# A change to a kernel

A Trainium2 kernel in Tile. Each change is traced through the code before it is run; then its result is given, and at the end why.

## The inputs

From the reference program:

~~~python
D_MODEL = 1024
BATCH = 1
SEQ = 1024
DEPTH = 1
SSM_D_INNER = D_MODEL
SSM_HEAD_DIM = 64
SSM_HEADS = SSM_D_INNER // SSM_HEAD_DIM
SSM_GROUPS = 4
SSM_D_STATE = 128
SSM_CONV = 4
SSM_CHUNK = 128
SSM_CONV_DIM = SSM_D_INNER + 2 * SSM_GROUPS * SSM_D_STATE
SB_HEAD_DIM = 128
SB_HEADS = 4
SB_QBLK = 128
NSA_HEAD_DIM = 64
NSA_Q_HEADS = 8
NSA_KV_HEADS = 2
CMP_STRIDE = 16
CMP_LEN = 2 * CMP_STRIDE
SEL_BLOCK = 64
N_SEL = 8
WINDOW = 512
NSA_QBLK = 32
D_FF = 11 * D_MODEL // 4
FFN_CONV = 3
NORM_EPS = 1e-6
NEG = -1e30
BIG = 1e30
IN_SPLIT_SIZES = (SSM_D_INNER, SSM_CONV_DIM, SSM_HEADS, 3 * SB_HEADS * SB_HEAD_DIM,
                  NSA_Q_HEADS * NSA_HEAD_DIM, 6 * NSA_KV_HEADS * NSA_HEAD_DIM, 3 * NSA_Q_HEADS, 3 * D_MODEL)
D_IN = sum(IN_SPLIT_SIZES)
kernel_name = "hybrid_ssd_stickbreak_nsa_block"
~~~

The reference program's inputs, by name, type and shape:

~~~text
x: float32 [1, 1024, 1024]
pre_mix_norm: float32 [1, 1024]
w_in: float32 [1, 1024, 9000]
ssm_conv_w: float32 [1, 4, 2048]
ssm_conv_b: float32 [1, 2048]
ssm_dt_bias: float32 [1, 16]
ssm_a_log: float32 [1, 16]
ssm_d: float32 [1, 16]
ssm_norm: float32 [1, 1024]
cmp_pos_k: float32 [1, 32, 64]
cmp_w1_k: float32 [1, 2048, 64]
cmp_w2_k: float32 [1, 64, 64]
cmp_pos_v: float32 [1, 32, 64]
cmp_w1_v: float32 [1, 2048, 64]
cmp_w2_v: float32 [1, 64, 64]
w_br_ssm: float32 [1, 1024, 1024]
w_br_sb: float32 [1, 512, 1024]
w_br_nsa: float32 [1, 512, 1024]
w_out: float32 [1, 1024, 1024]
post_mix_norm: float32 [1, 1024]
pre_ffn_norm: float32 [1, 1024]
ffn_w_up: float32 [1, 1024, 5632]
ffn_conv_w: float32 [1, 3, 5632]
ffn_conv_b: float32 [1, 5632]
ffn_w_down: float32 [1, 2816, 1024]
post_ffn_norm: float32 [1, 1024]
~~~

## The kernel

This version passes the check below. Parts that the changes do not touch are left out, as marked.

~~~python
import itertools
from contextlib import ExitStack
import numpy as np
import concourse.bass as bass
import concourse.tile as tile
from concourse import mybir
from concourse._compat import with_exitstack
F32 = mybir.dt.float32
R32 = mybir.dt.float32r
BF = mybir.dt.bfloat16
AF = mybir.ActivationFunctionType
OP = mybir.AluOpType
AX = mybir.AxisListType.X
PSUM = bass.MemoryType.PSUM
DRAM = bass.MemoryType.DRAM
T = 1024
DM = 1024
EPS = 1e-6
NEG = -1e30
NFF = 22
HEADS_G = 4
SB_SCALE = 128.0 ** -0.5
PV_PRE, PV_FFN, PV_SSM, PV_D, PV_CW, PV_CB, PV_FW, PV_FB, PV_PM, PV_PF = np.cumsum(
    [0, 8, 8, 8, 8, 64, 16, 132, 44, 8]).tolist()
PV_N = PV_PF + 8
C_ID, C_TI, C_MD, C_ME, C_TS, C_NT, C_SM = [128 * i for i in range(7)]
C_N = 8 * 128
SWAP = 32, 127
# ... lines 29 to 74 left out
def layout(a):
    def units(w, cols, width=128):
        w = w[:, cols]
        k = w.shape[0] // 128
        u = w.shape[1] // width
        return np.ascontiguousarray(
            w.reshape(k, 128, u, width).transpose(2, 1, 0, 3).reshape(u, 128, k * width))
    def per_channel(v):
        v = v.reshape(-1, v.shape[-1] // 128, 128) if v.ndim > 1 else v.reshape(1, -1, 128)
        return v.transpose(2, 1, 0).reshape(128, -1)
# ... lines 85 to 89 left out
    XB, SB, NQ, NK, NG, MG, DT = 1024, 3088, 4624, 5136, 5904, 5928, 3072
# ... lines 91 to 120 left out
    out.update(
        xT=np.ascontiguousarray(x.T), wfm=wfm, pv=np.ascontiguousarray(pv),
        hv=np.ascontiguousarray(np.stack([g["ssm_dt_bias"], g["ssm_a_log"]])),
        pos=np.ascontiguousarray(np.tile(np.stack([g["cmp_pos_k"], g["cmp_pos_v"]]).transpose(2, 0, 1), (2, 1, 1))
                                 .reshape(128, 64)),
        w1=np.ascontiguousarray(np.stack([g["cmp_w1_k"], g["cmp_w1_v"]]).reshape(2, 16, 2, 64, 64)
                                .transpose(0, 2, 3, 1, 4).reshape(2, 128, 1024)),
        w2=np.ascontiguousarray(np.stack([g["cmp_w2_k"], g["cmp_w2_v"]])),
        wb_ssm=units(g["w_br_ssm"], ar(DM)), wb_sb=units(g["w_br_sb"], ar(DM)),
        wb_nsa=units(g["w_br_nsa"], ar(DM)), wo=units(g["w_out"], ar(DM)),
        wup=units(up, fch), **{f"wdn{i}": d for i, d in enumerate(dns)},
        **{f"wds{i}": d for i, d in enumerate(dns7)})
    return out
TM_CHUNKS = [(0, 256), (256, 512), (512, 768), (768, 1064)]
DOWN7 = [6, 10, 14, 18]
DOWN = [(0, 2), (2, 4)]
LAST = [(0, 512), (512, 768), (768, 1024)]
START_GATES = 1
N_GATES = 12
SB_GATES = (12, 14, 16, 18, 22, 24)
SB_LATE = 24
NSA_FILL = (2, 0)
NSA_SLOTS = 9
NSA_LAG = 3
NSA_EARLY = 32
NSA_LEAD = 0
NSA_SWITCH = (10, 1)
MM_LAG = 3
SB_FILL = (2.2, 2.2, 2.2, 2)
SSD_AT = (0, 1, 8, 9)
X_BUFS = 36
W_BUFS = (3, 4, 4)
U_BUFS = 4
U0_BUFS = 6
U1_BUFS = 2
SNAPS = 6
OSQ = 6
ORDER7 = (1, 2, 6, 7, 5, 4, 3)
N_FIRST = 4
SB_SLO = 1
SB_WLO = 0
O_POOL = (0, 2)
H_POOL = (0, 1, 3, 5)
T_POOL = (range(8), (0, 1, 2))
T_AT = 3
@with_exitstack
def trunk(ctx: ExitStack, tc: tile.TileContext, A: dict, outT: bass.AP, dbg=None):
    nc = tc.nc
    act = nc.scalar.activation
    V, P = nc.vector, nc.gpsimd
    in_order = [False]
    def pe(f):
        def g(*a, **k):
            i = f(*a, **k)
            return tc.keep_in_program_order(i) if in_order[0] else i
        return g
    mm, tr = pe(nc.tensor.matmul), pe(nc.tensor.transpose)
    def fl(ap):
        return ap.bitcast(F32)
    cp = ctx.enter_context(tc.tile_pool(name="const", reuse_waits="tile", bufs=1))
    dram = ctx.enter_context(tc.tile_pool(name="scratch", reuse_waits="tile", bufs=1, space=DRAM))
    wp = ctx.enter_context(tc.tile_pool(name="w", reuse_waits="tile", bufs=1))
    TABLE = "natural_log_exp_and_others"
    nc.scalar.preload_act_table_set(TABLE)
    tab = cp.tile([128, C_N], F32, name="tab")
    pv = cp.tile([128, PV_N], F32, name="pv")
    ones = cp.tile([128, 128], F32, name="ones")
    V.memset(ones, 1.0)
    eps = cp.tile([128, 1], F32, name="eps")
    V.memset(eps, EPS)
    ident = tab[:, C_ID:C_ID + 128]
    tri_i = tab[:, C_TI:C_TI + 128]
    rtab = cp.tile([128, 256], R32, name="rtab")
    tri_s_r, neg_tri_r = [rtab[:, 128 * i:128 * (i + 1)] for i in range(2)]
    sb_mask = tab[:, C_SM:C_SM + 256]
    def rsqrt_mean(r, v, ps, n):
        act(r, ps, AF.Ln, scale=1.0 / n, bias=eps)
        V.tensor_scalar(v, ps, 1.0 / n, EPS, op0=OP.mult, op1=OP.add)
        act(r, r, AF.Exp, scale=-0.5)
        V.tensor_tensor(v, v, r, op=OP.mult)
        V.scalar_tensor_tensor(v, v, -0.5, r, op0=OP.mult, op1=OP.mult)
        V.scalar_tensor_tensor(r, v, 1.5, r, op0=OP.add, op1=OP.mult)
    def sigmoid(dst, src):
        act(dst, src, AF.Exp, scale=-1.0)
        act(dst, dst, AF.Ln, bias=1.0)
        act(dst, dst, AF.Exp, scale=-1.0)
    def pvc(base, i, n=1):
        return pv[:, base + i:base + i + n]
    scr = {}
    def scratch(name, shape):
        scr[name] = dram.tile(shape, F32, name=name, tag=name)
        return scr[name]
# ... lines 213 to 217 left out
    def load_w(src, n, tiles=None, raw=None):
        if raw is None:
            raw = wp.tile([128, n], F32, name="wraw", bufs=2)
        nc.sync.dma_start(raw, src)
        hi, lo = tiles or (wp.tile([128, n], R32, name="whi", bufs=2), wp.tile([128, n], R32, name="wlo", bufs=2))
        act(hi, raw, AF.Copy)
        (V if tiles else P).tensor_tensor(lo, raw, fl(hi), op=OP.subtract)
        return hi, lo
    def fm_unit(pool, w, rhs, nk, halves=(0, 1)):
        hi, lo = w
        out = []
        for h in halves:
            ps = pool.tile([128, 512], F32, name="dense", tag="dense")
            for k in range(nk):
                s = slice(k * 128, (k + 1) * 128)
                for a, b in ((hi, 0), (hi, 1), (lo, 0)):
                    mm(ps, a[:, s], rhs(k, h)[b], start=k == 0 and a is hi and b == 0, stop=k == nk - 1 and a is lo)
            out.append(ps)
        return out
    def half_unit(pool, w, rhs, nk, h, out):
        ps = pool.tile([128, 512], F32, name="dense", tag="dense")
        out.append(ps)
        hi, lo = w
        for k in range(nk):
            s = slice(k * 128, (k + 1) * 128)
            for a, b in ((hi, 0), (hi, 1), (lo, 0)):
                mm(ps, a[:, s], rhs(k, h)[b], start=k == 0 and a is hi and b == 0, stop=k == nk - 1 and a is lo)
            yield
    def hs(h):
        return slice(h * 512, (h + 1) * 512)
    def conv(o, h, ps, taps, bias, halo):
        n = len(taps) - 1
        act(o, ps, AF.Identity, bias=bias, scale=taps[0])
        if h == 0:
            V.tensor_copy(halo[:, :n], ps[:, 512 - n:])
        for d in range(1, n + 1):
            V.scalar_tensor_tensor(o[:, d:], ps[:, :512 - d], taps[d], o[:, d:], op0=OP.mult, op1=OP.add)
            if h == 1:
                V.scalar_tensor_tensor(o[:, :d], halo[:, n - d:n], taps[d], o[:, :d], op0=OP.mult, op1=OP.add)
    st1 = ctx.enter_context(ExitStack())
    hx = ExitStack()
    hp = hx.enter_context(tc.tile_pool(name="hT", reuse_waits="tile", bufs=1))
    h_hi = hp.tile([128, 8, T], R32, name="h_hi")
    h_lo = hp.tile([128, 8, T], R32, name="h_lo")
    psd = st1.enter_context(tc.tile_pool(name="psd", reuse_waits="tile", bufs=2, space=PSUM))
    psa = st1.enter_context(tc.tile_pool(name="psa", reuse_waits="tile", bufs=1, space=PSUM))
    def h_rhs(k, h):
        s = slice(h * 512, (h + 1) * 512)
        return h_hi[:, k, s], h_lo[:, k, s]
    PS_BUFS = dict(s=2, t=2, o=1, b=1)
    def ps_(tag, dt=F32):
        return psa.tile([128, 512], dt, name="ps_" + tag, tag=tag, bufs=PS_BUFS[tag])
    def ps_s():
        return ps_("s")
    def ps_t():
        return ps_("t")
    def ps_o():
        return ps_("o")
    def ps_b(dt=F32):
        return ps_("b", dt)
    def ps_tb():
        return ps_("t", BF)
    early = ExitStack()
    xp = early.enter_context(tc.tile_pool(name="xt", side="right", reuse_waits="tile", bufs=1))
    def x_t(dt=R32):
        return xp.tile([128, 512], dt, name="x", bufs=X_BUFS)
    start = ExitStack()
    tmw = start.enter_context(tc.tile_pool(name="tm_w", side="right", reuse_waits="tile", bufs=1))
    n1 = ExitStack()
    n1p = n1.enter_context(tc.tile_pool(name="n1", side="right", reuse_waits="tile", bufs=1))
    def tm_part(ci, p, eng, tmw):
        n = 2 * (TM_CHUNKS[ci][1] - TM_CHUNKS[ci][0])
        raw = tmw.tile([128, 592], F32, name="traw", bufs=2)[:, :n]
        nc.sync.dma_start(raw, A[f"wtm{ci}"][p])
        hi = tmw.tile([128, 592], R32, name="thi", bufs=4)[:, :n]
        lo = tmw.tile([128, 592], R32, name="tlo", bufs=4)[:, :n]
        act(hi, raw, AF.Copy)
        eng.tensor_tensor(lo, raw, fl(hi), op=OP.subtract)
        return hi, lo
    def load_tm(ci, pool):
        return [tm_part(ci, p, P, pool) for p in range(4)]
    def tm_products(ps, ci, ws, t, k):
        n = TM_CHUNKS[ci][1] - TM_CHUNKS[ci][0]
        hi, lo = ws[k // 2]
        s = slice((k % 2) * n, (k % 2 + 1) * n)
        ts = slice(t * 128, (t + 1) * 128)
        for m, (a, b) in enumerate(((h_hi, hi), (h_hi, lo), (h_lo, hi))):
            mm(ps[:, :n], a[:, k, ts], b[:, s], start=k == 0 and m == 0, stop=k == 7 and m == 2)
# ... lines 306 to 318 left out
    def first_half(h, tiles):
        ss = n1p.tile([128, 512], F32, name="ss", bufs=2)
        for k in range(8):
# ... lines 322 to 326 left out
            else:
                sq = n1p.tile([128, 512], F32, name="sq", bufs=2)
                act(sq, x, AF.Square)
                V.tensor_tensor(ss, ss, sq, op=OP.add)
        for n in range(0, 4, len(tiles[0])):
            pss = [f() for f in tiles[n // len(tiles[0])]]
            for k in range(8):
                for m, ps in enumerate(pss):
                    tm_products(ps, 0, tm0, 4 * h + n + m, k)
            yield pss
        yield ss
    def ps_d():
        return psd.tile([128, 512], F32, name="dense", tag="dense")
    def norm(h, ss):
# ... lines 341 to 343 left out
        rt, v, rq = [n1p.tile([128, 4], F32, name=f"r{n}", bufs=2) for n in "tvq"]
        rsqrt_mean(rt, v, ps[:, 0:4], DM)
        V.tensor_scalar(rq, rt, 0.125, None, op0=OP.mult)
        rb = n1p.tile([128, 4, 128], F32, name="rb")
# ... lines 348 to 352 left out
    def q_out(ci, t, ps, scale):
        q = tmw.tile([128, 256], F32, name="q_out", bufs=2)
        act(q, ps[:, :256], AF.Copy, scale=scale)
        nc.scalar.dma_start(q_d[ci, t], q)
    def normalise(h, r):
        for k in range(8):
            x = xs[h][k]
            V.scalar_tensor_tensor(x, x, pvc(PV_PRE, k), r, op0=OP.mult, op1=OP.mult)
            act(h_hi[:, k, hs(h)], x, AF.Copy)
            (P if k % 2 else V).tensor_tensor(h_lo[:, k, hs(h)], x, fl(h_hi[:, k, hs(h)]), op=OP.subtract)
    for h, tiles in ((0, [[ps_s, ps_s, ps_t, ps_t]]), (1, [[ps_o, ps_d], [ps_s, ps_s]])):
        *pss, ss = first_half(h, tiles)
        rq, r = norm(h, ss)
        for n, ps in enumerate(itertools.chain(*pss)):
            q_out(0, 4 * h + n, ps, rq[:, n:n + 1])
        normalise(h, r)
    n1.close()
    def token_major(ci, ws, evict):
        for t in range(8):
            ps = (ps_t, ps_s)[t % 2]()
            for k in range(8):
                tm_products(ps, ci, ws, t, k)
            evict(t, ps)
    token_major(1, load_tm(1, tmw), lambda t, ps: q_out(1, t, ps, 0.125))
    start.close()
    U_CMP, U_SB, U_SSM, U_GATE = 0, 2, 14, 38
    def unit_steps(u, evict):
        w = load_w(A["wfm"][u], 1024)
        for h in range(2):
            ps, = fm_unit(psd, w, h_rhs, 8, halves=(h,))
            evict(h, ps)
            yield
    def fine_steps(u, evict):
        w = load_w(A["wfm"][u], 1024)
        for h in range(2):
            out = []
            yield from half_unit(psd, w, h_rhs, 8, h, out)
            evict(h, out[0])
    class Fill:
        def __init__(self, *gens):
            self.g = itertools.chain(*gens)
        def take(self, n):
            for _ in itertools.islice(self.g, n):
                pass
        def rest(self):
            for _ in self.g:
                pass
    turn = [0]
    def weights7(wx, src0, src1, n):
        raws = []
        for m, src in enumerate((src0, src1)):
            raw = (wx if turn[0] % 3 == 2 else wp).tile([128, 1024], F32, name="wraw", bufs=1 + (turn[0] % 3 < 2))[:, :2 * n]
            turn[0] += 1
            nc.sync.dma_start(raw, src)
            raws.append(raw)
        a11, a12, a21, a22 = [r[:, s] for r in raws for s in (slice(0, n), slice(n, 2 * n))]
        whi, wlo = [wp.tile([128, 1024], R32, name=f"w{x}", bufs=2)[:, :2 * n] for x in ("hi", "lo")]
        ahi, alo = [wx.tile([128, 512], R32, name=f"a{x}", bufs=1)[:, :n] for x in ("hi", "lo")]
        act(whi, raws[0], AF.Copy)
        P.tensor_tensor(wlo, raws[0], fl(whi), op=OP.subtract)
        f31, f24 = [wx.tile([128, 1024], F32, name=f"uf{x}", bufs=1)[:, :2 * n] for x in range(2)]
        (h31, l31), (h24, l24) = [[wx.tile([128, 1024], R32, name=f"u{x}")[:, :2 * n] for x in ("hi", "lo")]
                                  for _ in range(2)]
        u3, u1, u2, u4 = [x[:, s] for x in (f31, f24) for s in (slice(0, n), slice(n, 2 * n))]
        P.tensor_tensor(u1, a21, a22, op=OP.add)
        P.tensor_tensor(u2, u1, a11, op=OP.add)
        P.tensor_tensor(u4, u2, a12, op=OP.add)
        act(h24, f24, AF.Copy)
        P.tensor_tensor(l24, f24, fl(h24), op=OP.subtract)
        P.tensor_tensor(u3, a11, a21, op=OP.add)
        act(h31, f31, AF.Copy)
        P.tensor_tensor(l31, f31, fl(h31), op=OP.subtract)
        act(ahi, a22, AF.Copy)
        P.tensor_tensor(alo, a22, fl(ahi), op=OP.subtract)
        lo, up = slice(0, n), slice(n, 2 * n)
        return {1: (whi[:, lo], wlo[:, lo]), 2: (whi[:, up], wlo[:, up]), 3: (h24[:, up], l24[:, up]),
                4: (ahi, alo), 5: (h31[:, up], l31[:, up]), 6: (h24[:, lo], l24[:, lo]), 7: (h31[:, lo], l31[:, lo])}
    def product(ps, w, rhs, q, first):
        hi, lo = w[q]
        for k, b in enumerate(rhs[q]):
            s = slice(k * 128, (k + 1) * 128)
            for n, (x, y) in enumerate(((hi, b[0]), (hi, b[1]), (lo, b[0]))):
                mm(ps, x[:, s], y, start=first and k == 0 and n == 0, stop=k == len(rhs[q]) - 1 and n == 2,
                   skip_group_check=True)
    def combos(b11, b12, b21, b22, eng):
        eng.tensor_tensor(b22, b12, b22, op=OP.subtract)
        eng.tensor_tensor(b12, b11, b12, op=OP.subtract)
        eng.tensor_tensor(b11, b22, b11, op=OP.subtract)
        eng.tensor_tensor(b21, b11, b21, op=OP.add)
    gp = hx.enter_context(tc.tile_pool(name="gp", reuse_waits="tile", bufs=2))
    def gates(j0, j1, steps=unit_steps):
        for j in range(j0, j1):
            def evict(h, ps):
                e = gp.tile([128, 512], F32, name="gate_e")
                sigmoid(e, ps)
                nc.sync.dma_start(g_d[j * 128:(j + 1) * 128, hs(h)], e)
            yield from steps(U_GATE + j, evict)
    s_d = scratch("s_d", [24 * 128, T])
    def ssm_units():
        wx = early.enter_context(tc.tile_pool(name="wx0", side="right", reuse_waits="tile", bufs=2))
        ev = early.enter_context(tc.tile_pool(name="ev", side="right", reuse_waits="tile", bufs=2))
# ... lines 454 to 467 left out
        Fill(gates(0, START_GATES)).rest()
        def snap(ps):
            t = x_t(F32)
            act(t, ps, AF.Copy)
            return t
        for q, m in itertools.product(range(4), (0, 2, 1)):
            u0 = 6 * q + 2 * m
            halos = [ev.tile([128, 4], F32, name="halo", bufs=4) for _ in range(2)]
            def evict(n, h, ps):
                o = ev.tile([128, 512], F32, name="o")
                if m < 2:
                    cu = q * 4 + 2 * m + n
                    conv(o, h, ps, [pvc(PV_CW, 4 * cu + 3 - d) for d in range(4)], pvc(PV_CB, cu), halos[n])
                act(o, o if m < 2 else ps, AF.Silu)
                nc.sync.dma_start(s_d[(u0 + n) * 128:(u0 + n + 1) * 128, hs(h)], o)
            w = weights7(wx, A["wfm"][U_SSM + u0], A["wfm"][U_SSM + u0 + 1], 512)
            x, y, z, v = ps_d(), ps_s(), ps_t(), (ps_o, ps_b)[m % 2]()
            product(x, w, rhs, 1, True)
            s1 = snap(x)
            product(y, w, rhs, 2, True)
            V.tensor_tensor(y, y, s1, op=OP.add)
            evict(0, 0, y)
            product(x, w, rhs, 6, False)
            s2 = snap(x)
            product(z, w, rhs, 7, True)
            product(x, w, rhs, 5, False)
            s3 = snap(x)
            product(v, w, rhs, 4, True)
            V.tensor_tensor(s2, z, s2, op=OP.subtract)
# ... lines 497 to 506 left out
    keep = both.enter_context(tc.tile_pool(name="keep", side="right", reuse_waits="tile", bufs=1))
    dte = keep.tile([128, 2, 8, 16], F32, name="dte")
    dta = keep.tile([128, 8, 16], F32, name="dta")
    nac = keep.tile([128, 8, 16], F32, name="nac")
    eac = keep.tile([128, 8, 16], F32, name="eac")
    eend = keep.tile([128, 8, 16], F32, name="eend")
    ac_d = scratch("ac_d", [2, 8, 16, 128])
    sel = keep.tile([16, 8], R32, name="sel")
    V.tensor_tensor(sel, ident[0:16, 0:8], ident[0:16, 8:16], op=OP.add)
    ident_b = keep.tile([128, 128], BF, name="ident_b")
    V.tensor_copy(ident_b, ident)
    mask_d = keep.tile([128, 128], BF, name="mask_d")
# ... lines 519 to 522 left out
    hd = both.enter_context(tc.tile_pool(name="sb_ssd", side="right", reuse_waits="tile", bufs=2))
    def row_t(n, dt=F32):
        return hd.tile([128, T], dt, name=f"row{n}")
    def ssm_rows(q, ns, row=row_t):
        for n in ns:
            r = row(n)
            nc.sync.dma_start(r, s_d[(6 * q + n) * 128:(6 * q + n + 1) * 128, :])
            ssm[q].append(r)
# ... lines 531 to 536 left out
    lop = st2.enter_context(tc.tile_pool(name="lo", reuse_waits="tile", bufs=1))
    third = both.enter_context(tc.tile_pool(name="third", side="right", reuse_waits="tile", bufs=2))
    def third_t(n, dt=F32):
        return third.tile([128, T], dt, name=f"third{n}")
    bt0 = both.enter_context(tc.tile_pool(name="br0", side="right", reuse_waits="tile", bufs=2))
# ... lines 542 to 547 left out
    def __init__(self, d):
        self.__dict__.update(d)
def nsa_stage(nc, tc, es, env):
    E = L(env)
    A, act, V, P, mm, tr, fl = E.A, E.act, E.V, E.P, E.mm, E.tr, E.fl
    ident, ps_s, ps_t, ps_o, ps_b, ps_tb = E.ident, E.ps_s, E.ps_t, E.ps_o, E.ps_b, E.ps_tb
    kp = es.enter_context(tc.tile_pool(name="nsa_k", reuse_waits="tile", bufs=1))
    V_hi = kp.tile([128, 8, 2, 2, 65], R32, name="V_hi")
    V_lo = kp.tile([128, 8, 2, 2, 65], R32, name="V_lo")
# ... lines 557 to 559 left out
    sg = kp.tile([128, 8, 24], F32, name="sg")
    KC = [kp.tile([128, 128], F32, name=f"KC{g}") for g in range(2)]
    VC = [kp.tile([128, 128], F32, name=f"VC{g}") for g in range(2)]
    qa = kp.tile([128, 8, 8, 3], F32, name="qa")
    nc.sync.dma_start(qa.rearrange("p a b c -> p (a b c)"), A["c_qa"])
    fa = kp.tile([128, 8, 2, 16], F32, name="fa")
    nc.sync.dma_start(fa.rearrange("p a b c -> p (a b c)"), A["c_fa"])
    some = kp.tile([128, 1], F32, name="some")
    nc.sync.dma_start(some, A["c_some"])
    ident_b, mask_d = E.ident_b, E.mask_d
    mask_e = kp.tile([128, 128], BF, name="mask_e")
    V.tensor_copy(mask_e, E.tab[:, C_ME:C_ME + 128])
    start = ExitStack()
    tmw = start.enter_context(tc.tile_pool(name="tm_w2", side="right", reuse_waits="tile", bufs=1))
    early = ExitStack()
    wk = early.enter_context(tc.tile_pool(name="nsa_w", side="right", reuse_waits="tile", bufs=1))
    ks_ = ExitStack()
    kt = ks_.enter_context(tc.tile_pool(name="nsa_kt", side="right", reuse_waits="tile", bufs=1))
    ktm = kt.tile([128, 8, 256], F32, name="ktm")
    dtr = wk.tile([128, 8, 40], F32, name="dtr")
    def ev_keys(t, ps):
        V.tensor_copy(ktm[:, t, :], ps[:, :256])
    def ev_values(t, ps):
        pv = ps[:, :256].rearrange("p (a g d) -> p a g d", a=2, g=2)
        act(V_hi[:, t, :, :, 0:64], pv, AF.Copy)
        V.tensor_tensor(V_lo[:, t, :, :, 0:64], pv, fl(V_hi[:, t, :, :, 0:64]), op=OP.subtract)
        V.tensor_copy(dtr[:, t, :], ps[:, 256:296])
    q_d = E.q_d
    ck_ = ExitStack()
    ck = ck_.enter_context(tc.tile_pool(name="cmp", reuse_waits="tile", bufs=1))
    pos = ck.tile([128, 2, 2, 8, 2], F32, name="pos")
    nc.sync.dma_start(pos.rearrange("p s b l q -> p (s b l q)"), A["pos"])
    half = [slice(0, 64), slice(64, 128)]
    for s in range(2):
        w1 = ck.tile([128, 16, 64], F32, name="w1", bufs=2)
        nc.sync.dma_start(w1.rearrange("p l o -> p (l o)"), A["w1"][s])
        w2 = ck.tile([64, 2, 64], F32, name="w2", bufs=2)
        for d in range(2):
            nc.sync.dma_start(w2[:, d, :], A["w2"][s])
        kk = [ck.tile([128, 8, 128], F32, name=f"kk{b}", bufs=1) for b in range(2)]
        def evict(h, ps):
            for b, g, q in itertools.product(range(2), range(2), range(2)):
                V.tensor_tensor(kk[b][half[q], :, g * 64 + h * 32:g * 64 + (h + 1) * 32],
                                ps[half[g]].rearrange("p (c l q) -> p q l c", l=8, q=2)[:, q],
                                pos[half[g], s, b, :, q, None].to_broadcast([64, 8, 32]), op=OP.add)
# ... lines 605 to 610 left out
        e = ck.tile([128, 64], F32, name="ce", bufs=2)
# ... lines 612 to 615 left out
        ht = ck.tile([64, 2, 2, 64], F32, name="ht", bufs=2)
# ... lines 617 to 632 left out
    kg = es.enter_context(tc.tile_pool(name="nsa_kg", reuse_waits="tile", bufs=1))
    K1 = [kg.tile([128, T], R32, name=f"K1_{a}") for a in range(2)]
    K2 = [kg.tile([128, T], R32, name=f"K2_{a}") for a in range(2)]
    kx_ = ExitStack()
    kx = kx_.enter_context(tc.tile_pool(name="nsa_kx", reuse_waits="tile", bufs=1))
    k_d = [E.dram.tile([192, T], F32, name=f"k_d{a}", tag=f"k_d{a}") for a in range(2)]
    for a in range(2):
        augf = kx.tile([128, T], F32, name="augf", bufs=1)
        nc.sync.dma_start(augf[64:128, :], A["c_aug"][a])
        V.tensor_copy(K1[a][64:128, :], augf[64:128, :])
    def keys(g):
        for a in range(2):
            k1, k2 = (K1[a], K2[a]) if g == 0 else (kx.tile([64, T], R32, name="k1"), kx.tile([128, T], R32, name="k2"))
            for c in range(2):
                p = ps_s()
                kd = kt.tile([128, 4, 2, 64], F32, name="kd", bufs=2)
# ... lines 649 to 659 left out
    def next_keys(a, c0, c1):
        nc.sync.dma_start(fl(K1[a][0:64, c0:c1]), k_d[a][0:64, c0:c1])
        nc.sync.dma_start(fl(K2[a][:, c0:c1]), k_d[a][64:192, c0:c1])
# ... lines 663 to 671 left out
    hv = wk.tile([128, 2, 16], F32, name="hv")
    nc.sync.dma_start(hv, bass.AP(tensor=A["hv"].tensor, offset=A["hv"].offset, ap=[[0, 128], [16, 2], [1, 16]]))
    dz = wk.tile([128, 8, 16], F32, name="dz")
    V.tensor_tensor(dz, dtr[:, :, 0:16], hv[:, 0:1, :].to_broadcast([128, 8, 16]), op=OP.add)
    da = wk.tile([128, 8, 16], F32, name="da")
# ... lines 677 to 680 left out
    ea = wk.tile([128, 16], F32, name="ea")
# ... lines 682 to 686 left out
    wk = es.enter_context(tc.tile_pool(name="nsa_q", reuse_waits="tile", bufs=2))
    def compressed(g, i):
        qs = wk.tile([128, 256], F32, name="q_in", bufs=3)
        nc.sync.dma_start(qs, q_d[g, i])
        qd = wk.tile([128, 4, 2, 64], F32, name="qd", bufs=2)
# ... lines 692 to 696 left out
        qT = wk.tile([128, 2, 128], F32, name="qT", bufs=1)
# ... lines 698 to 702 left out
        bias = wk.tile([128, 256], F32, name="cbias")
        nc.sync.dma_start(bias, A["c_bias"][g * 8 + i])
        p = wk.tile([128, 4, 64], F32, name="cp")
        pf = p.rearrange("p h n -> p (h n)")
        V.tensor_tensor(pf, ps, bias, op=OP.add)
        m4 = wk.tile([128, 8], F32, name="m4")
# ... lines 709 to 715 left out
        aug = wk.tile([128, 4, 32], BF, name="aug", bufs=3)
        P.memset(aug, 0.0)
        P.tensor_copy(aug[:, :, 0:3], qa[:, i, g * 4:(g + 1) * 4, :])
        if i >= 4:
            imp = wk.tile([128, 64], F32, name="imp")
            V.tensor_reduce(imp, p.rearrange("p h n -> p n h"), axis=AX, op=OP.add)
            im = wk.tile([128, 16], F32, name="im")
# ... lines 723 to 727 left out
            top = wk.tile([128, 8], F32, name="top")
            V.max(top, im)
            left = wk.tile([128, 16], F32, name="left")
# ... lines 731 to 738 left out
        pT = wk.tile([128, 2, 128], F32, name="pT", bufs=1)
# ... lines 740 to 744 left out
        y = wk.tile([128, 4, 64], F32, name="yacc", bufs=4)
# ... lines 746 to 748 left out
        Q1 = wk.tile([128, 512], R32, name="Q1", bufs=3)
        Q2 = wk.tile([128, 512], R32, name="Q2", bufs=3)
# ... lines 751 to 763 left out
    def maxima(g, i):
        Q1 = res[g, i][0]
        k0s = (0, max(0, i - 4))
        mx = wk.tile([128, 4, 2, 2], F32, name="mx")
        P.memset(mx, -3e38)
        for h in range(4):
            for a in range(2):
# ... lines 771 to 773 left out
                for n, (c0, c1) in enumerate(parts):
# ... lines 775 to 778 left out
                    mm(pm[:, :w], Q1[0:96, h * 128:(h + 1) * 128], K1[a][0:96, c0:c1], start=True,
                       stop=not (edge or last))
                    if edge:
                        mm(pm[:, 0:128], ident_b, mask_e, start=False, stop=not last)
# ... lines 783 to 786 left out
        m = wk.tile([128, 4, 2], F32, name="m")
        V.tensor_reduce(m, mx, axis=AX, op=OP.max)
        MM = wk.tile([128, 4, 32], BF, name="MM")
# ... lines 790 to 799 left out
    def attend():
        run = []
        def score(g, i, a, kb):
# ... lines 803 to 807 left out
            w = wk.tile([128, 4, 128], F32, name="wT", bufs=W_BUFS[0])
# ... lines 809 to 815 left out
            hi = wk.tile([128, 512], R32, name="wT_hi", bufs=W_BUFS[1])
            lo = wk.tile([128, 512], R32, name="wT_lo", bufs=W_BUFS[2])
# ... lines 818 to 821 left out
        def value(w, g, i, a, kb):
            k0 = max(0, i - 4) if a else 0
            if kb == k0:
                po[0] = ps_o()
            hi, lo = w
            mm(po[0][:65], V_hi[:, kb, a, g], hi, start=kb == k0, stop=False)
            mm(po[0][:65], V_lo[:, kb, a, g], hi, start=False, stop=False)
            mm(po[0][:65], V_hi[:, kb, a, g], lo, start=False, stop=kb == i)
            if kb == i:
                oT = wk.tile([128, 512], F32, name="oT", bufs=2)
                act(oT[:65], po[0][:65], AF.Copy)
                later.append((1, lambda: merge(oT, g, i, a)))
        def merge(oT, g, i, a):
            y = res[g, i][2]
# ... lines 836 to 839 left out
            f = wk.tile([128, 4], F32, name="of")
# ... lines 841 to 844 left out
            if a == 1:
                later.append((2, lambda: finish(g, i, y)))
        def finish(g, i, y):
            pt = ps_s()
            yf = y.rearrange("p h d -> p (h d)")
            for a in range(2):
                tr(pt[:, a * 128:(a + 1) * 128], yf[:, a * 128:(a + 1) * 128], ident)
            yT = wk.tile([128, 2, 128], F32, name="yT", bufs=1)
            act(yT.rearrange("p a b -> p (a b)"), pt[:, :256], AF.Copy)
            r0 = (12 + 2 * g) * 128
            nc.sync.dma_start(E.y_d[r0:r0 + 256, i * 128:(i + 1) * 128].rearrange("(a p) q -> p a q", p=128), yT)
# ... lines 856 to 870 left out
    E.in_order[0] = True
    att = attend()
    next(att)
    for n in range(-2, 17):
# ... lines 875 to 889 left out
        for m, b in enumerate(blocks):
# ... lines 891 to 895 left out
            idle = next(ga, 0) == 0
            ready = n != 7 or m >= NSA_SWITCH[0]
            if ready:
                idle = next(gb, 0) == 0 and idle
# ... lines 900 to 917 left out
    ac = [wk.tile([128, 128], dt, name=f"ac{n}", bufs=1) for n, dt in enumerate((R32, F32))]
# ... lines 919 to 922 left out
    E.in_order[0] = False
    fill.rest()
def sb_stage(nc, tc, es, env):
    E = L(env)
    A, act, V, P, mm, tr, fl = E.A, E.act, E.V, E.P, E.mm, E.tr, E.fl
    ident, ps_s, ps_t, ps_o, ps_b = E.ident, E.ps_s, E.ps_t, E.ps_o, E.ps_b
    hd, row_t = E.hd, E.row_t
    wk = es.enter_context(tc.tile_pool(name="sb_w", reuse_waits="tile", bufs=2))
    def project(h, res):
# ... lines 932 to 934 left out
        def ev_q(c, ps):
            s = E.hs(c)
            act(q_hi[:, s], ps, AF.Copy, scale=SB_SCALE)
            V.scalar_tensor_tensor(q_lo[:, s], ps, SB_SCALE, fl(q_hi[:, s]), op0=OP.mult, op1=OP.subtract)
        def ev_k(c, ps):
            s = E.hs(c)
            act(k_hi[:, s], ps, AF.Copy)
            V.tensor_tensor(k_lo[:, s], ps, fl(k_hi[:, s]), op=OP.subtract)
            hi, lo, src = [x.rearrange("p (t k) -> p t k", k=128) for x in (k_hi[:, s], k_lo[:, s], ps)]
            for m, n in (SWAP, SWAP[::-1]):
                act(hi[:, :, m], src[:, :, n], AF.Copy)
                V.tensor_tensor(lo[:, :, m], src[:, :, n], fl(hi[:, :, m]), op=OP.subtract)
        def ev_v(c, ps):
            vT = hd.tile([128, 512], F32, name="half")
# ... lines 949 to 952 left out
            pt = E.psd.tile([128, 512], F32, name="dense", tag="dense")
# ... lines 954 to 961 left out
    def chain(h, c, ps_z, ps_out, q_hi, q_lo, k_hi, k_lo, v_hi, v_lo):
        def tl(nm, dt=F32, bufs=None):
            return wk.tile([128, 512], dt, name=nm, tag=f"{nm}{c}", bufs=bufs)
# ... lines 965 to 967 left out
        def cols(kb):
            j = kb - 4 * c
            return j, min(max(j, 0) * 128, 256), slice(kb * 128, (kb + 1) * 128)
        def strict(x, kb):
            j, c0, _ = cols(kb)
            if j >= 0:
                dg = slice(c0, (j + 1) * 128)
                V.tensor_tensor(x[:, dg], x[:, dg], E.sb_mask[:, 256 - (dg.stop - c0):], op=OP.min)
# ... lines 976 to 1022 left out
        y = wk.tile([128, 512], F32, name="ysb", bufs=2)
# ... lines 1024 to 1056 left out
def ssd_stage(nc, tc, es, env):
    E = L(env)
    A, act, V, P, mm, tr, fl = E.A, E.act, E.V, E.P, E.mm, E.tr, E.fl
    ident, ps_s, ps_t, ps_o, ps_b, pvc = E.ident, E.ps_s, E.ps_t, E.ps_o, E.ps_b, E.pvc
    wk = es.enter_context(tc.tile_pool(name="ssd_w", reuse_waits="tile", bufs=2))
    def scan(q, x0, x1, B, C):
        xs = x0, x1
        state = wk.tile([128, 4, 64], F32, name="state")
        ac = E.hd.tile([128, 512], R32, name="half")[:16]
# ... lines 1066 to 1069 left out
        def front(c):
# ... lines 1071 to 1074 left out
            dec = wk.tile([128, 4, 128], F32, name="dec")
# ... lines 1076 to 1082 left out
            xd = wk.tile([128, 2, 4, 64], F32, name="xd", bufs=4)
            V.tensor_tensor(xd, pt[:, None, :256].rearrange("p a (h d) -> p a h d", h=4).to_broadcast([128, 2, 4, 64]),
                            E.dte[:, :, c, hs, None].to_broadcast([128, 2, 4, 64]), op=OP.mult)
            Bc = wk.tile([128, 2, 128], F32, name="Bc", bufs=4)
            act(Bc.rearrange("p a s -> p (a s)"), pt[:, 256:512], AF.Copy)
            W = wk.tile([128, 4, 128], F32, name="W", bufs=4)
            P.tensor_tensor(W, dec, Bc[:, 1:2, :].to_broadcast([128, 4, 128]), op=OP.mult)
            return c, cs, xd, W, Bc
        def back(c, cs, xd, W, Bc):
            pb = bank_b()
            if c > 0:
                mm(pb[:, :256], C[:, cs], sf, start=True, stop=True)
                yi = wk.tile([128, 4, 64], F32, name="yi")
# ... lines 1096 to 1157 left out
def tail_stage(nc, tc, es, env):
    E = L(env)
    A, act, V, P, mm, tr, fl, pvc = E.A, E.act, E.V, E.P, E.mm, E.tr, E.fl, E.pvc
    load_w, fm_unit = E.load_w, E.fm_unit
    mp = es.enter_context(tc.tile_pool(name="hi", reuse_waits="tile", bufs=1))
    def hi_t(dt=R32):
        return mp.tile([128, 512], dt, name="hi", bufs=16)
    def lo_t(dt=R32):
        return E.lop.tile([128, 512], dt, name="lo", bufs=16)
# ... lines 1167 to 1169 left out
    bt = br.enter_context(tc.tile_pool(name="br", reuse_waits="tile", bufs=2))
    yq = None
    def load_y(k):
        if k >= 12:
            whole = [(E.third_t, E.row_t)[k < 14](2 * (k % 2) + m, R32) for m in range(2)]
        elif k < 8:
            whole = [yq.tile([128, T], R32, name=n) for n in ("yhi", "ylo")]
# ... lines 1177 to 1187 left out
        def __init__(self):
            self.n = 0
        def tile(self, *a, **k):
            self.n += 1
            return (E.ps_o, E.ps_b)[self.n % 2]()
    part = {}
    psd = Two()
    for n, (br_i, k0, nk, src) in enumerate(((2, 12, 4, "wb_nsa"), (1, 8, 4, "wb_sb"), (0, 0, 8, "wb_ssm"))):
        if n == 2:
            yq = br.enter_context(tc.tile_pool(name="yq", side="right", reuse_waits="tile", bufs=8))
        ys = [load_y(k0 + k) for k in range(nk)]
        for j in range(8):
            pss = fm_unit(psd, load_w(A[src][j], nk * 128), lambda k, h: ys[k][h], nk)
            e = (bt if n else E.bt0).tile([128, T], F32, name="ge")
            nc.sync.dma_start(e, E.g_d[(br_i * 8 + j) * 128:(br_i * 8 + j + 1) * 128, :])
            for h in range(2):
                b = e[:, hs(h)]
                d = b
                if n == 0:
                    d = part[h, j] = lo_t(F32)
                V.tensor_tensor(d, pss[h], b, op=OP.mult)
                if n == 1:
                    P.tensor_tensor(part[h, j], part[h, j], b, op=OP.add)
# ... lines 1211 to 1215 left out
        if n == 0:
            E.both.close()
            E.st1.close()
            psd = es.enter_context(tc.tile_pool(name="psd2", reuse_waits="tile", bufs=6, space=PSUM))
            psn = es.enter_context(tc.tile_pool(name="psn", reuse_waits="tile", bufs=2, space=PSUM))
    br.close()
    up_ = es.enter_context(tc.tile_pool(name="up", side="right", reuse_waits="tile", bufs=U_BUFS))
    op2 = es.enter_context(tc.tile_pool(name="o", reuse_waits="tile", bufs=1))
    def x_t(dt=R32):
        return op2.tile([128, 512], dt, name="x", bufs=26)
    op = ExitStack()
    ow = op.enter_context(tc.tile_pool(name="ow", reuse_waits="tile", bufs=2))
    rows = []
    for h in range(2):
        o = [x_t(F32) for _ in range(8)]
        rows.append(o)
        def sumsq(sums, src, eng=V):
            sq = ow.tile([128, 512], F32, name="osq", bufs=OSQ)
            act(sq, src, AF.Square)
            if sums[0] is None:
                sums[0] = sq
            else:
                eng.tensor_tensor(sums[0], sums[0], sq, op=OP.add)
        def rstd(*sums):
            ps = psn.tile([128, 512], F32, name="psn", tag="psn")
            for n, (ss,) in enumerate(sums):
                mm(ps, E.ones, ss, start=n == 0, stop=n == len(sums) - 1)
            V.tensor_scalar(ss, ps, 1.0 / DM, EPS, op0=OP.mult, op1=OP.add)
            act(ps, ps, AF.Ln, scale=1.0 / DM, bias=E.eps)
            act(ps, ps, AF.Exp, scale=-0.5)
            V.tensor_tensor(ss, ss, ps, op=OP.mult)
            V.scalar_tensor_tensor(ss, ss, -0.5, ps, op0=OP.mult, op1=OP.mult)
            V.scalar_tensor_tensor(ps, ss, 1.5, ps, op0=OP.add, op1=OP.mult)
            return ps
        ss = [None]
        for j in range(8):
            ps, = fm_unit(psd, load_w(A["wo"][j], 1024), lambda k, _: mix[h, k], 8, halves=(h,))
            act(o[j], ps, AF.Copy)
            sumsq(ss, ps)
        r = rstd(ss)
        ss, st = [None], [None]
        for j in range(8):
            x = ow.tile([128, 512], F32, name="ox", bufs=8)
# ... lines 1259 to 1279 left out
    wx = wx_.enter_context(tc.tile_pool(name="wx", reuse_waits="tile", bufs=2))
    fw = es.enter_context(tc.tile_pool(name="ffn", side="right", reuse_waits="tile", bufs=1))
    def bank():
        return psd.tile([128, 512], F32, name="dense", tag="dense")
    def snap(ps):
        s = up_.tile([128, 512], F32, name="snap", bufs=SNAPS)
        act(s, ps, AF.Copy)
        return s
    m_d = E.scratch("m_d", [NFF * 128, T])
    m7_d = E.scratch("m7_d", [4 * len(DOWN7) // 2 * 7 * 128, 512])
    def conv(u, h, ps, st):
        s = u % 2
        if h == 0:
            st["halo", s] = halos[:, 4 * (u % 16):4 * (u % 16) + 4]
        st[s, h] = up_.tile([128, 512], F32, name=f"u{s}", bufs=(U0_BUFS, U1_BUFS)[s])
        E.conv(st[s, h], h, ps, [pvc(PV_FW, 3 * u + 2 - d) for d in range(3)], pvc(PV_FB, u), st["halo", s])
        if s == 0:
            act(ps, st[0, h], AF.Gelu_apprx_tanh)
            st["gelu", h] = ps
    halos = psn.tile([128, 512], F32, name="psn", tag="psn")
    even = {}
    def in_pairs(f):
        return DOWN7[0] <= f < DOWN7[-1] + 4
    def m7_rows(p, q):
        r = (7 * p + q - 1) * 128
        return m7_d[r:r + 128, :]
# ... lines 1306 to 1322 left out
    def combine(p, b11, b12, b21, b22):
        t7, t6, t4 = [up_.tile([128, 512], F32, name="snap", bufs=SNAPS) for _ in range(3)]
        def one():
            V.tensor_tensor(t7, b12, b22, op=OP.subtract)
            V.tensor_tensor(b12, b11, b12, op=OP.subtract)
            for q, t in ((7, t7), (5, b12)):
                nc.sync.dma_start(m7_rows(p, q), t)
        def two():
            V.tensor_tensor(t6, t7, b11, op=OP.subtract)
            V.tensor_tensor(t4, t6, b21, op=OP.add)
            for q, t in ((6, t6), (4, t4)):
                nc.sync.dma_start(m7_rows(p, q), t)
        return one, two
    def deferred():
        if later:
            later.pop(0)()
    def up_half(f, h, st):
        for s in range(2):
            u = 2 * f + s
            ps, = fm_unit(psd, load_w(A["wup"][u], 1024), lambda k, h: h2[h, k], 8, halves=(h,))
            conv(u, h, ps, st)
        gated(f, h, st)
    def up_pair(f, rhs, between=None):
        st = {}
        w = E.weights7(wx, A["wup"][2 * f], A["wup"][2 * f + 1], 512)
        x, y, z = bank(), bank(), bank()
        v = psn.tile([128, 512], F32, name="psn", tag="psn")
        E.product(x, w, rhs, 1, True)
        s1 = snap(x)
        E.product(y, w, rhs, 2, True)
        V.tensor_tensor(y, y, s1, op=OP.add)
        conv(2 * f, 0, y, st)
        deferred()
        E.product(x, w, rhs, 6, False)
        s2 = snap(x)
        if between:
            between()
        E.product(z, w, rhs, 7, True)
        V.tensor_tensor(s2, z, s2, op=OP.subtract)
        E.product(x, w, rhs, 5, False)
        s3 = snap(x)
        E.product(v, w, rhs, 4, True)
        V.tensor_tensor(v, v, s2, op=OP.add)
# ... lines 1366 to 1379 left out
    for k in range(4):
# ... lines 1381 to 1385 left out
        t2, t1, t4, t3 = lows
        for q, t in ((6, t2), (7, t3)):
            rhs[q][k] = hi, lo = x_t(), x_t()
            act(hi, t, AF.Copy)
            V.tensor_tensor(lo, t, fl(hi), op=OP.subtract)
        parts += [(5, k, t1, hi_t), (4, k, t4, lo_t)]
    for q, k, t, place in sorted(parts, key=lambda x: (-x[0], x[1])):
        rhs[q][k] = hi, lo = place(), x_t()
        act(hi, t, AF.Copy)
        V.tensor_tensor(lo, t, fl(hi), op=OP.subtract)
    acc = []
    def split_in(src):
        hi, lo = hi_t(), lo_t()
        return split_to(hi, lo, src)
    def split_to(hi, lo, src, by_psum=False):
        nc.sync.dma_start(fl(lo), src)
        whole = fl(lo)
        if by_psum:
            whole = psn.tile([128, 512], F32, name="psn", tag="psn")
            act(whole, fl(lo), AF.Copy)
        act(hi, fl(lo), AF.Copy)
        V.tensor_tensor(lo, whole, fl(hi), op=OP.subtract)
        return hi, lo
    def m_split(f, h):
        return split_in(m_d[f * 128:(f + 1) * 128, hs(h)])
    def m_sets(c):
        sets = [{}, {}]
        for n, q in enumerate(ORDER7):
            for i, st in enumerate(sets):
                if (2 * c + i) % 3 == 2 and n < 5:
                    hi, lo = x_t(), x_t()
                else:
                    hi, lo = hi_t(), lo_t()
                st[q] = split_to(hi, lo, m7_rows(2 * c + i, q), c > 0)
        return sets
    def down7(c, sets):
        def product2(ps, q, n, first):
            hi, lo = w[q]
            for k in range(2):
                s = slice((2 * n + k) * 128, (2 * n + k + 1) * 128)
                b = sets[k][q]
                for m, (x, y) in enumerate(((hi, b[0]), (hi, b[1]), (lo, b[0]))):
                    mm(ps, x[:, s], y, start=first and k == 0 and m == 0, stop=k == 1 and m == 2,
                       skip_group_check=True)
        end = None
        for d in range(2):
            w = E.weights7(wx, A[f"wds{c}"][d, 0], A[f"wds{c}"][d, 1], 512)
            x, y, z = [[bank(), bank()] for _ in range(3)]
            for q, ps, start, h, m, op in ((1, x, True, 0, 0, OP.add), (2, y, True, 0, 0, OP.add),
                                           (6, x, False, 0, 1, OP.subtract), (7, z, True, 1, 1, OP.add),
                                           (5, x, False, 1, 1, OP.subtract), (4, z, False, 0, 1, OP.add),
                                           (3, x, False, 1, 0, OP.add)):
                for n in range(2):
                    product2(ps[n], q, n, start)
                    a = acc[h][4 * d + 2 * n + m]
                    end = V.tensor_tensor(a, a, ps[n], op=op)
        return end
    def m_chunk(f0, nf):
        return {(f, h): m_split(f, h) for h in range(2) for f in range(f0, f0 + nf)}
    def down_first(f0, nf, ms):
        for j in range(8):
            pss = fm_unit(psd, load_w(A["wdn0"][j], nf * 128), lambda k, h: ms[f0 + k, h], nf)
            for h, ps in enumerate(pss):
                a = x_t(F32)
                acc[h].append(a)
                act(a, ps, AF.Copy)
    acc = [[], []]
    ms0, sets = {}, []
    def parts_first():
        ms0.update(m_chunk(*DOWN[0]))
        sets.extend(m_sets(0))
    for f in range(N_FIRST, NFF):
        up_pair(f, rhs, parts_first if f == NFF - 1 else None)
    while later:
        deferred()
    tc.keep_in_program_order(nc.scalar.preload_act_table_set(E.TABLE))
    down_first(*DOWN[0], ms0)
    for c in range(len(DOWN7)):
        if c:
            sets = m_sets(c)
        end = down7(c, sets)
        if c == 2:
            late = end
    last = len(DOWN) - 1
    f0, nf = DOWN[last]
    ms = [[None, None] for _ in range(nf)]
    ws = []
    def w_split(j, place):
        ws.append(load_w(A[f"wdn{last}"][j], 512, place, up_.tile([128, 512], F32, name="snap", bufs=SNAPS)))
    for k in range(nf):
        ms[k][0] = m_split(f0 + k, 0)
    for j in range(4):
        w_split(j, (x_t(), x_t()))
    for k in range(nf):
        ms[k][1] = m_split(f0 + k, 1)
    for j in range(4, 8):
        w_split(j, (hi_t(), lo_t()))
    wx_.close()
    x1p = es.enter_context(tc.tile_pool(name="x1", reuse_waits="tile", bufs=1))
    x1s = [x1p.tile([128, 8, 512], F32, name=f"x1_{h}") for h in range(2)]
    with tc.issue_after(late.ins):
        for h in range(2):
            nc.sync.dma_start(x1s[h], E.x1_d[:, hs(h)].rearrange("(a p) t -> p a t", p=128))
    ended = None
    def norm_rows(ss, W):
        n = W // 128
        ps, r = [psn.tile([128, 512], F32, name="psn", tag="psn") for _ in range(2)]
        for m in range(n):
            mm(ps[:, m:m + 1], ss[:, m * 128:(m + 1) * 128], E.ones[:, 0:1], start=True, stop=True)
        rt, v = [fw.tile([128, 4], F32, name=f"r{x}", bufs=2) for x in "tv"]
        E.rsqrt_mean(rt[:, :n], v[:, :n], ps[:, :n], DM)
        rb = up_.tile([128, 512], F32, name="u1", bufs=U1_BUFS)
        act(rb[:, :W].rearrange("p (n t) -> p n t", t=128), rt[:, :n, None].to_broadcast([128, n, 128]), AF.Copy)
        for m in range(n):
            tr(r[:, m * 128:(m + 1) * 128], rb[:, m * 128:(m + 1) * 128], E.ident)
        return r
    def start_norm(h, s, ss):
        W = s.stop - s.start
        r = norm_rows(ss, W)
        end = s.stop == 512 and h == 1
        for j in range(8):
            a = acc[h][j][:, s]
            V.tensor_tensor(a, a, r[:, :W], op=OP.mult)
            (P if j in T_POOL[end] else V).tensor_tensor(a, x1s[h][:, j, s], a, op=OP.add)
            nc.sync.dma_start(E.outT[j * 128:(j + 1) * 128, h * 512 + s.start:h * 512 + s.stop], a)
    for s0, s1 in LAST:
        h = s0 // 512
        s = slice(s0 - h * 512, s1 - h * 512)
        W = s1 - s0
        ss = up_.tile([128, 512], F32, name="u0", bufs=U0_BUFS)
        for j in range(8):
            ps = bank()
            hi, lo = ws[j]
            for k in range(nf):
                for n, (a, b) in enumerate(((hi, 0), (hi, 1), (lo, 0))):
                    mm(ps[:, :W], a[:, k * 128:(k + 1) * 128], ms[k][h][b][:, s], start=k == 0 and n == 0,
                       stop=k == nf - 1 and n == 2)
            a = acc[h][j][:, s]
            V.tensor_tensor(a, a, ps[:, :W], op=OP.add)
            if j == 0:
                act(ss[:, :W], a, AF.Square)
            else:
                sq = up_.tile([128, 512], F32, name="snap", bufs=SNAPS)
# ... lines 1529 to 1536 left out
def kernel(**inputs):
# ... lines 1538 to 1542 left out
    A = {k: nc.dram_tensor("in_" + k, v.shape, mybir.dt.from_np(v.dtype), kind="ExternalInput").ap()
         for k, v in arrays.items()}
    outT = nc.dram_tensor("out_0_dram", (DM, T), F32, kind="ExternalOutput").ap()
# ... lines 1546 to 1550 left out
~~~

## The check

Each version is built for the chip and then run in the instruction-level simulator with its race detector on. The run must end, and the outputs must be finite and agree with the reference within bounds. A version can fail by a data race, a semaphore race, a deadlock, NaN or inf, wrong values, a read of memory that it has not written, or a refusal by the build. The simulator fills memory that was never written with NaN and refuses most reads of bytes that still belong to an earlier tile. Tile gives a tile its slot at its first write; tiles of one tag take their slots in the order in which the code first writes them, while other ready work may be reordered; a deadlock over slots is found when the kernel is built. The race detector takes semaphore waits and drains, with what follows from them, as order. Queue order serves between TensorE's matmuls and transposes, except in the row-tile case below; on another engine it does not order a compute instruction's write after an earlier compute instruction's read, whatever the distance. It also counts as data races, when nothing orders them, two engines on one PSUM bank and 32-partition quadrant, reads included; two matmuls from different row tiles of one tiling mode into one bank and quadrant; and two Pool instructions in which different Q7 cores both read or both write the same 16 partitions, the cores being counted from each operand's start partition. A wait on an engine's compute instruction covers its earlier compute instructions. Most reads of SBUF or PSUM bytes last written under another tensor's name are refused, padding included.

## Change 1, to the kernel above

~~~diff
--- before.py
+++ after.py
@@ -153,7 +153,7 @@
 U_BUFS = 4
 U0_BUFS = 6
 U1_BUFS = 2
-SNAPS = 6
+SNAPS = 5
 OSQ = 6
 ORDER7 = (1, 2, 6, 7, 5, 4, 3)
 N_FIRST = 4
@@ -1418,7 +1418,9 @@
                     hi, lo = hi_t(), lo_t()
                 st[q] = split_to(hi, lo, m7_rows(2 * c + i, q), c > 0)
         return sets
-    def down7(c, sets):
+    def weights(c, d):
+        return E.weights7(wx, A[f"wds{c}"][d, 0], A[f"wds{c}"][d, 1], 512)
+    def down7(c, sets, w0=None):
         def product2(ps, q, n, first):
             hi, lo = w[q]
             for k in range(2):
@@ -1429,7 +1431,7 @@
                        skip_group_check=True)
         end = None
         for d in range(2):
-            w = E.weights7(wx, A[f"wds{c}"][d, 0], A[f"wds{c}"][d, 1], 512)
+            w = weights(c, d) if d or c else w0
             x, y, z = [[bank(), bank()] for _ in range(3)]
             for q, ps, start, h, m, op in ((1, x, True, 0, 0, OP.add), (2, y, True, 0, 0, OP.add),
                                            (6, x, False, 0, 1, OP.subtract), (7, z, True, 1, 1, OP.add),
@@ -1443,8 +1445,14 @@
     def m_chunk(f0, nf):
         return {(f, h): m_split(f, h) for h in range(2) for f in range(f0, f0 + nf)}
     def down_first(f0, nf, ms):
+        n = nf * 128
         for j in range(8):
-            pss = fm_unit(psd, load_w(A["wdn0"][j], nf * 128), lambda k, h: ms[f0 + k, h], nf)
+            raw = up_.tile([128, 512], F32, name="snap", bufs=SNAPS)[:, :n]
+            nc.sync.dma_start(raw, A["wdn0"][j])
+            hi, lo = [up_.tile([128, n], R32, name=f"f{x}", bufs=2) for x in ("hi", "lo")]
+            act(hi, raw, AF.Copy)
+            P.tensor_tensor(lo, raw, fl(hi), op=OP.subtract)
+            pss = fm_unit(psd, (hi, lo), lambda k, h: ms[f0 + k, h], nf)
             for h, ps in enumerate(pss):
                 a = x_t(F32)
                 acc[h].append(a)
@@ -1459,11 +1467,12 @@
     while later:
         deferred()
     tc.keep_in_program_order(nc.scalar.preload_act_table_set(E.TABLE))
+    w7 = weights(0, 0)
     down_first(*DOWN[0], ms0)
     for c in range(len(DOWN7)):
         if c:
             sets = m_sets(c)
-        end = down7(c, sets)
+        end = down7(c, sets, w7)
         if c == 2:
             late = end
     last = len(DOWN) - 1
~~~

### Trace

1. The hunks in order.
   - `SNAPS` 6 to 5: tag `snap` of pool `up` (SBUF, 2048 B per partition each).
   - New `weights(c, d)`, a wrapper of `E.weights7(wx, ...)`; `down7` gains `w0=None`.
   - In `down7`, `w = weights(c, d) if d or c else w0`.
   - `down_first` leaves `load_w` (tags `wraw`, `whi`, `wlo` of `w`) for a `snap` raw tile and new tags `fhi`, `flo`, bufs 2, in `up`.
   - `w7 = weights(0, 0)` is called before `down_first`; `down7(c, sets, w7)` passes it. No PSUM tag changes.

2. Which weights each trip gets. c=0, d=0: `d or c` is 0, so `w0` = `w7`, made from `A["wds0"][0, 0]` and `[0, 1]`. c=0, d=1: `weights(0, 1)`. c=2, d=0: `weights(2, 0)`. c=3, d=1: `weights(3, 1)`. `w7` is also passed on later trips but never chosen, so it is not read after its slots are reused. `product2` reads the enclosing `w`, still assigned before its first call.

3. Does the early call shift the `turn` counter, and so which pool holds each raw? Only `weights7` executes `turn[0] += 1`. `down_first` never called it, before or after. The sequence of calls is still f=4..21, then (0,0), (0,1), (1,0) and so on, so every raw lands in the same pool as before.

4. Can holding `w7` across `down_first` starve a tag? `w7` holds one `whi` and one `wlo` of two, the sole `ahi`/`alo`, and both `uhi` and both `ulo`. Their last readers are the c=0, d=0 products, which follow `down_first`. Had `load_w` stayed, j=0 would take the second `whi` and j=1 would reuse it after j=0. The new body names only `snap`, `fhi`, `flo`, the `dense` bank and `x`. The previous owners of `w7`'s slots are read by the products of f=20 and f=21, all earlier in the code. The hold meets no request for those tags until `weights(0, 1)`, after `w7`'s products in the code:
   - `weights(0, 1)` is called after the d=0 loop of `product2` calls.
   - Its ahi/alo writes wait for product 4 of d=0, which waits on nothing from d=1.

5. `down_first` by hand. `DOWN[0]` is (0, 2), so n = 256. `raw` is `[128, 512][:, :256]`. The old code loaded `A["wdn0"][j]` into a 256-column tile, so the source shape matches. `hi`, `lo` are [128, 256] R32. `fm_unit` with nk=2 reads columns 0:128 and 128:256. For j=0 the DMA writes raw, `act(hi, raw, AF.Copy)` writes hi, and `P.tensor_tensor(lo, raw, fl(hi), ...)` writes lo; all bytes read are written under their own tile's name. j=2 reuses fhi slot 0 after the six matmuls of each half of j=0. j=5 reuses the first raw's slot after that raw's Copy and subtract. j=7 has the same shape. These readers depend on nothing later.

6. Is each operand legal? Copy from SBUF F32 to SBUF R32 on ScalarE, and a Pool subtract with all operands in SBUF, are the forms `load_w` used. GpSimd touches no PSUM here. Tile supplies the semaphores between DMA, ScalarE, Pool and TensorE, so the new tiles are ordered like the old ones. The local `n` is not captured by the lambda, which uses `f0`, `k`, `h`.

7. Does `snap` with five slots deadlock in the up phase? In `up_pair` the first writes run s1, then `deferred()`, s2, s3. `combine` yields `one` (writes t7) and `two` (writes t6, t4). The long-lived tile is t7, written in `one` and last read in `V.tensor_tensor(t6, t7, b11, ...)`. If `one` runs in pair f and `two` in pair f+1, the order is t7, s2, s3, s1', t6, t4. At t6 exactly five tiles have been begun, counting t6, so it gets the fifth slot even if no other has been freed. t4 then needs one of the five to be freed, and t7 can be: t7's readers are its store DMA and the t6 subtract, both already issued. No cycle on the printed lines.

8. The margin in step 7 is zero at t6 if no other tile has been freed. The rest of `up_pair` and `gated` is left out; whether they write `snap` or call `deferred` again cannot be seen. A second `deferred` would shorten t7's life. The printed algebra needs s1 for y, s2 for v, and s3 for the last output with z, so no further snap is indicated by the printed lines.

9. The end of the up phase. `while later: deferred()` runs any remaining `one` and `two`: t7, t6, t4, three of five slots. `parts_first` writes only hi and lo tiles. In the last chunk, eight `w_split` raws rotate through five slots, each freed after its Copy and subtract. In the `LAST` loop, `sq` takes a slot; its remaining use is partly left out, and only one such allocation per trip is printed.

10. SBUF space, per partition, in the tail.
   - `w`: wraw 8192, whi 8192, wlo 8192 = 24576.
   - `hi` 32768, `lo` 32768, `o` (26 tiles) 53248.
   - `wx`: wraw 4096, ahi+alo 4096, uf0+uf1 8192, uhi+ulo 16384 = 32768; later `x1` is 2 × 16384 = 32768.
   - `up`: snap 10240, u0 12288, u1 4096, fhi+flo 2 × 2 × 1024 = 4096; 30720.

11. The `up` sum needs comparing with the old one: 12288 + 12288 + 4096 = 28672 before, so growth is 4096 − 2048 = 2048. The printed constants are tab 4096, pv 304 × 4 = 1216, ones 512, rtab 1024, eps 32 padded: 6880. `ffn` r tiles: 128. Total: 24576 + 32768 + 32768 + 53248 + 32768 + 30720 = 206848, plus 7008 = 213856.

12. The Trainium skill's SBUF page gives about 208 KiB usable, that is 212992. The total in step 11 is 864 above that, while the old total would be 211808, 1184 below. Is each term certain to coexist? The `x` pool holds 26 × 2048 = 53248, confirmed. `up`: 5 × 2048 = 10240, 6 × 2048 = 12288, 2 × 2048 = 4096, plus 4096 = 30720, confirmed. `w`: three tags of 2 × 4096, confirmed. `hi` and `lo`: 16 × 2048 each, confirmed.

13. Can the pools overlap or be smaller? `up` opens before and outlives `wx_`. `w` and `const` are opened on the outer `ctx`. `lop` is entered on `st2`, and `lo_t` is still called in the last chunk. The `wx` raw is real: `turn[0] % 3 == 2` occurs during the up phase, and `x1` needs 32768 on its own. `ffn` is open throughout. Every listed pool but `x1` is alive at `down_first`, and again, with `x1` in place of `wx`, when `x1` opens. Left-out lines can only add tags.

14. Is the ceiling sharp? The skill derives it as 224 − 16 = 208 KiB, with an approximate sign. The old sum fits under it by 1184, and growth is 2048. Only a smaller descriptor scratch, unseen in the left-out setup of `kernel`, would admit the new sum. The scratch setting is not visible.

15. Weighing. Dataflow, slot order and operand legality close on printed lines; the snap interval fits with no spare slot. The first fault met is space: 213856 B of simultaneously live pools against about 208 KiB, a refusal when the build allocates. It does not depend on a schedule. The doubt is the exact reserve chosen in the unseen setup. The forecast is a build refusal for lack of SBUF.

Verdict before the run: the build refuses it (chance of passing: 42 in 100).

### Result

The version was refused by the build.

~~~text
ValueError: Not enough space for pool "wx" with 32 kb per partition, max_allocated=0 in MemoryType.SB. There was 31.125 kb per partition left
  Pool allocated at kernel.py:1280
  line 1556, in kernel: trunk(tc, A, outT)
~~~

## Trying a fix

Steps 11 to 15 found this: pool "wx" asks 32 kb and finds 31.125, so 896 bytes are missing after `up` grew by 2048. A repair must return that; one buffer each for `fhi` and `flo` returns 2048, restoring the old total and room for `ffn`.

~~~diff
--- before.py
+++ after.py
@@ -1450,5 +1450,5 @@
             raw = up_.tile([128, 512], F32, name="snap", bufs=SNAPS)[:, :n]
             nc.sync.dma_start(raw, A["wdn0"][j])
-            hi, lo = [up_.tile([128, n], R32, name=f"f{x}", bufs=2) for x in ("hi", "lo")]
+            hi, lo = [up_.tile([128, n], R32, name=f"f{x}", bufs=1) for x in ("hi", "lo")]
             act(hi, raw, AF.Copy)
             P.tensor_tensor(lo, raw, fl(hi), op=OP.subtract)
~~~

`up` returns to 28672 bytes, so `wx` finds 33.125 kb and leaves 1152 bytes for `ffn`, as before the change. Each later `fhi` or `flo` write waits for the previous trip's matmuls, which need nothing from that later trip, so no cycle arises. The main risk is the one in step 8: five `snap` slots during the up phase, where left-out lines may need a sixth. The early `w7` hold looks sound. Chance of passing: 80 in 100.

The patched version passed the check.

The patched version passes the check; it was not run on a chip. The patch cures the fault for the check by making `up` really smaller. It gives up the overlap in which one trip of `down_first` writes `fhi` and `flo` while the previous trip's matmuls still read theirs. The early call of `weights`, the separate tags and `SNAPS = 5` stay. The 1152 bytes left are arithmetic, which the run does not print. The try credits steps 11 to 15 with too much: they forecast that the live pools would exceed the budget, while the pool's name at the refusal, the 31.125 kb and the missing 896 bytes come from the build's message.

## Why change 1 failed

A pool must fit in the bytes left per partition when it is opened. That rule comes from the build's message; the code supplies the sizes. Before the change, `down_first` borrowed tags `wraw`, `whi` and `wlo` of pool `w`, which other callers keep alive anyway, so its tiles added no storage. Leaving them therefore frees nothing, and the one `snap` tile given up pays for only half of the 4096 B of new tags.

On a chip. The build refuses this version, so no program exists and nothing reaches a chip.

The trace in hindsight. The forecast was right. Steps 10 to 12 decided it, by adding the live pools.

Step 13, "`ffn` is open throughout", holds at `down_first` and at `x1`, but not at the refusal: `fw` is entered after `wx`, so its 128 B were not yet taken. Step 12, "864 above", is thus not the shortage at the refusal. The printed pools without `ffn` exceed 212992 by 736, so 160 B lie in tags that are not printed, or the ceiling is lower by as much. Step 12, "1184 below", which step 14 repeats, is false as the room that was left: the old margin was 1152 B at `wx`, 1024 B after the `ffn` tiles counted in step 11.

Step 14's doubt about the reserve is settled against the version. Step 8 rested on left-out lines; the patched version keeps `SNAPS = 5` and passes, which settles its doubt for the check.

To carry over. When tiles move from a shared pool to new tags in another pool, add the new tags in full, count as freed only tags that no other caller keeps at their size, and sum the pools alive when each later pool opens.
